# A change to a kernel

A Trainium2 kernel in raw Bass. Each change is traced through the code before it is run; then its result is given, and at the end why.

## The inputs

From the reference program:

~~~python
D_MODEL = 1024
BATCH = 1
SEQ = 256
DEPTH = 1
HEAD_DIM = 64
N_HEADS_A = D_MODEL // (2 * HEAD_DIM)
N_HEADS_B = D_MODEL // (2 * HEAD_DIM)
WIDTH_A = N_HEADS_A * HEAD_DIM
WIDTH_B = N_HEADS_B * HEAD_DIM
MIX_WIDTH = WIDTH_A + WIDTH_B
N_IDX_HEADS = 8
IDX_DIM = 64
TOPK_MAX = 256
D_FF = 2816
N_BUCKETS = 32
MAX_DISTANCE = 128
SPARSE_BLOCK = 32
SB_BLOCK = 128
N_SUBLAYERS = 3
N_MOD = 3 * N_SUBLAYERS
EPS = 1e-6
IN_SIZES = [WIDTH_A, WIDTH_A, WIDTH_A, N_IDX_HEADS * IDX_DIM, IDX_DIM, N_IDX_HEADS,
            WIDTH_B, WIDTH_B, WIDTH_B]
IN_COLS = sum(IN_SIZES)
IN_SPLITS = list(np.cumsum(IN_SIZES)[:-1])
FOURIER_GROUPS = 4
FOURIER_WIDTH = D_MODEL // 2
FOURIER_GROUP_DIM = FOURIER_WIDTH // FOURIER_GROUPS
MLA_HEADS = 8
QK_NOPE_DIM = 64
QK_ROPE_DIM = 32
V_HEAD_DIM = (D_MODEL // 2) // MLA_HEADS
Q_LORA_RANK = 384
KV_LORA_RANK = 256
Q_BLOCK = 128
ROPE_THETA = 10000.0
NORM_EPS = 1e-6
N_ADA = 9
SPLIT_1 = FOURIER_WIDTH
SPLIT_2 = SPLIT_1 + Q_LORA_RANK
def setup_inputs(seed=0):
    out = dict(first_inputs(seed))
    for name, value in second_inputs(seed + 1).items():
        if name != "x":
            out[name + "_2"] = value
    return out
def setup_inputs(seed=0):
    import zlib
    import numpy as np
    out = dict(_drawn_inputs(seed))
    spreads = {}
    factors = {'g_out_a': 5.218,
     'g_out_b': 5.179,
     'ada_b_2': 4.914,
     'ffn1_norm_2': 8.0,
     'mix_norm_2': 8.0,
     'q_norm_2': 8.0,
     'w_q_up_2': 8.0,
     'kv_norm_2': 8.0,
     'w_kv_up_2': 3.713,
     'w_mla_out_2': 3.765,
     'ffn2_norm_2': 55.033,
     'final_norm_2': 8.753}
    for name, (base, spread) in spreads.items():
        noise = np.random.default_rng([zlib.crc32(name.encode()), seed]).standard_normal(out[name].shape)
        drawn = base * np.exp(spread * noise) if base else spread * noise
        out[name] = __import__('jax').numpy.asarray(drawn.astype(out[name].dtype))
    for name, factor in factors.items():
        out[name] = (out[name] * factor).astype(out[name].dtype)
    return out
~~~

## The kernel

This version passes the check below. Parts that the changes do not touch are left out, as marked.

~~~python
from contextlib import ExitStack
import concourse.bass as bass
from concourse import mybir
F32 = mybir.dt.float32
F32R = mybir.dt.float32r
I32 = mybir.dt.int32
ALU = mybir.AluOpType
ACT = mybir.ActivationFunctionType
AX = mybir.AxisListType
P = 128
D = 1024
S = 256
T = S // P
KD = D // P
F = 2816
FC = 256
NC = F // FC
NB = 512
PIECE = 2048
H = 8
DH = 64
Q = 32
CAUSAL = 384
TOPK = 64
# ... lines 25 to 32 left out
SLOT_A, SLOT_B, SLOT_D, SLOT_E = 0, 1, 2, 3
# ... lines 34 to 36 left out
QL, KVL = 384, 256
def program(nc, a, out):
    ctx = ExitStack()
    with ctx:
# ... lines 41 to 46 left out
        nT = sb("nT", [P, KD, S])
# ... lines 48 to 66 left out
        vec_col = sb("vec_col", [P, 2, P])
        mod_col = sb("mod_col", [P, 6, 2, KD])
        c_in = sb("c_in", [P, 2, KD])
        c_act = sb("c_act", [P, 2, KD])
# ... lines 71 to 78 left out
        ps = ctx.enter_context(nc.psum_tensor("ps", [P, 8, NB], F32))
# ... lines 80 to 93 left out
        acc_flat = carve(0, 2 * ADA)
# ... lines 95 to 101 stand in the diff
        gate_folds = vec_rows[:, 1, 2 * Q:4 * Q].rearrange("p (i q) -> p i q", q=Q)
# ... lines 103 to 105 left out
        TQI, TQB, TKB, TKA, TQA = range(5)
# ... lines 107 to 141 left out
        w_used = [sem(f"w_used{s}") for s in range(4)]
# ... lines 143 to 152 left out
        toe_sb = sem("toe_sb")
# ... lines 154 to 160 stand in the diff
        pick_ready = sem("pick_ready")
        folded = sem("folded")
# ... lines 163 to 182 left out
        row_mm, row_silu, row_tr = map(sem, ["row_mm", "row_silu", "row_tr"])
        fsq_done = sem("fsq_done")
        dve_step = sem("dve_step")
        grp_out = sem("grp_out")
# ... lines 187 to 192 left out
        r_mm, r_out, loga_ready, a_exp, a_masked, ob_mm, ob_out = map(
            sem, ["r_mm", "r_out", "loga_ready", "a_exp", "a_masked", "ob_mm", "ob_out"])
        l_mm, l_out, lmax_ready, p_exp, p_tr, pT_out, oa_mm, oa_out = map(
            sem, ["l_mm", "l_out", "lmax_ready", "p_exp", "p_tr", "pT_out", "oa_mm", "oa_out"])
# ... lines 197 to 200 left out
        trig_arg, trig_done, trig_ready = map(sem, ["trig_arg", "trig_done", "trig_ready"])
        lat_sq, lat_ready, lat_tr, lat_out, lat_hi, lat_lo = map(
            sem, ["lat_sq", "lat_ready", "lat_tr", "lat_out", "lat_hi", "lat_lo"])
        up_out, qk_ready, qk_tr, qkT_out = map(sem, ["up_out", "qk_ready", "qk_tr", "qkT_out"])
        ya_out, yb_out = map(sem, ["ya_out", "yb_out"])
        s_mm, smax_ready, s_exp, s_tr, sT_out, om_mm, om_out = map(
            sem, ["s_mm", "smax_ready", "s_exp", "s_tr", "sT_out", "om_mm", "om_out"])
        omT_mm, omT_out, omT_hi, omT_lo = map(sem, ["omT_mm", "omT_out", "omT_hi", "omT_lo"])
# ... lines 209 to 219 stand in the diff
            "F1": (a["w_ffn_gate"][0, 1], a["w_ffn_up"][0, 1], a["w_ffn_down"][0, 1]),
            "F2": (a["ffn1_w_gate_2"][0], a["ffn1_w_up_2"][0], a["ffn1_w_down_2"][0]),
# ... lines 222 to 225 left out
        ada_steps = {
            "F0": [(w1, 2 * D, 3 * D, 0), (w1, 5 * D, 3 * D, 0)],
            "F1": [(w1, 8 * D, D, 0), (w2, 0, 3 * D, 1)],
# ... lines 229 to 237 stand in the diff
            "F2": [(0, 1, 3, 4), (D, 1, 4, 4)],
            "F2 late": [(ADA, 1, 6, 5), (ADA + D, 1, 7, 5)],
# ... lines 240 to 248 left out
        n_gates = {"F0": 0, "F1": 2, "F2": 4, "F3": 5}
# ... lines 250 to 260 stand in the diff
        w_out = a["w_out"][0].rearrange("(k p) n -> p k n", p=P)
        w_out2 = a["w_out_2"][0].rearrange("(k p) n -> p k n", p=P)
        GROUPS1 = [("vb", 3144), ("qi", 1536), ("qb", 2120), ("kb", 2632), ("ka", 512), ("qa", 0), ("va", 1024)]
        KI = 1
# ... lines 265 to 271 left out
        for stage, after in AFTER.items():
# ... lines 273 to 278 left out
        PAIRS = KD // 2
        TRB = {"F0": 0, "M1": 8, "O1": 16, "F1": 20, "F2": 28, "M2": 36, "O2": 44, "F3": 48}
        def raw(s, n=PIECE):
            return e_raw[:, 0:n] if s == SLOT_E else w_raw[:, s, 0:n]
        def hi(s, n=PIECE):
            return e_hi[:, 0:n] if s == SLOT_E else w_hi[:, s, 0:n]
        def lo(s, n=PIECE):
            return e_lo[:, 0:n] if s == SLOT_E else w_lo[:, s, 0:n]
# ... lines 287 to 293 left out
        def gate_up(f, half, c):
            first = isinstance(c, int) and c == 0
            if half:
                if first:
                    return FIRST_B[f], B0[f] if FIRST_B[f] == SLOT_B else D0[f]
                return SLOT_B, c + (B0[f] if FIRST_B[f] == SLOT_B else B0[f] - 1)
            if first:
                return SLOT_E, STAGES.index(f)
            return SLOT_A, c + (A0[f] - 1)
# ... lines 303 to 306 left out
        def piece2(name):
            i = ORDER2.index(name)
# ... lines 309 to 321 stand in the diff
        OUT0 = {"F0": 0, "M1": 3, "F1": 5, "F2": 8, "M2": 11, "F3": 13}
# ... lines 323 to 339 left out
        def _(sp):
# ... lines 341 to 346 left out
            def load(s, use, parts):
                raw_free(s, use)
                for dst, src in parts:
                    sp.dma_start(dst, src).then_inc(raw_loaded[s], 16)
            def load_k4(s, use, src, k0, c0, n, nk=4):
                dst = raw(s, nk * n).rearrange("p (k n) -> p k n", n=n)
                m = nk // 2
                load(s, use, [(dst[:, 0:m], src[:, k0:k0 + m, c0:c0 + n]),
                              (dst[:, m:nk], src[:, k0 + m:k0 + nk, c0:c0 + n])])
            def load_gu(f, half, c):
                wg, wu, _ = ffn_w[f]
                s, use = gate_up(f, half, c)
                dst = raw(s).rearrange("p (k g n) -> p k g n", g=2, n=FC)
                raw_free(s, use)
                for g, w in enumerate((wg, wu)):
                    src = w.rearrange("(k p) n -> p k n", p=P)[:, 4 * half:4 * half + 4, bass.ds(c * FC, FC)]
                    sp.dma_start(dst[:, :, g, :], src).then_inc(raw_loaded[s], 16)
            def load_down(f, c):
                s, use = down_piece(f, c)
                src = ffn_w[f][2].rearrange("(c p) n -> p c n", p=P)
                dst = raw(s).rearrange("p (k n) -> p k n", n=D)
# ... lines 368 to 371 left out
            def load_ada(f, half, j):
# ... lines 373 to 375 left out
                src = w.rearrange("(p j) n -> p j n", j=KD)
                wait(sp, ada_done[half], j + n_ada[f])
                settle(j)
                sp.dma_start(ada_raw[:, half, 0:n], src[:, bass.ds(j, 1), c0:c0 + n].rearrange("p a n -> p (a n)")
                             if not isinstance(j, int) else src[:, j, c0:c0 + n]).then_inc(ada_loaded[half], 16)
            def ffn_loads(f, next_e, next_b):
                if f != "F0":
# ... lines 383 to 390 stand in the diff
                    load_ada(f, 0, c - 1)
# ... lines 392 to 412 left out
            sp.dma_start(c_in[:, 0, :], a["c"].rearrange("a (p j) -> (a p) j", j=KD)).then_inc(c_loaded, 16)
            sp.dma_start(c_in[:, 1, :], a["c_2"].rearrange("a (p j) -> (a p) j", j=KD)).then_inc(c_loaded, 16)
            sp.dma_start(rel_in[0:BUCKETS, :], a["rel_bias"]).then_inc(rel_loaded, 16)
            sp.dma_start(onehot[0:BUCKETS, :], a["onehot"]).then_inc(rel_loaded, 16)
# ... lines 417 to 434 stand in the diff
            sp.dma_start(toe_dram.rearrange("(p n) -> p n", p=P), toe_bc.rearrange("p h n -> p (h n)"))\
# ... lines 436 to 438 left out
            def load2(name):
# ... lines 440 to 444 left out
                elif what == "q_up":
                    dst = raw(s, 3 * QL).rearrange("p (k n) -> p k n", n=QL)
                    src = a["w_q_up_2"][0].rearrange("(k p) n -> p k n", p=P)[:, :, h * QL:(h + 1) * QL]
# ... lines 448 to 450 left out
                else:
# ... lines 452 to 477 stand in the diff
            sp.dma_start(dft[:], a["dft_s"].rearrange("(k p) n -> p k n", p=P)).then_inc(dft_loaded, 16)
            sp.dma_start(dftd[:], a["dft_d"].rearrange("p (k n) -> p k n", n=P)).then_inc(dft_loaded, 16)
            wkv = a["w_kv_up_2"][0].rearrange("(k p) n -> p k n", p=P)
            dst = raw(SLOT_D).rearrange("p (k n) -> p k n", n=D)
# ... lines 482 to 569 left out
        def _(act):
            copy = lambda o, i: act.activation(o, i, ACT.Copy)
            def split_hi(s, use, n=PIECE):
                act.wait_ge(raw_loaded[s], use * 32 + 32)
                wait(act, w_used[s], use)
                copy(hi(s, n), raw(s, n)).then_inc(hi_ready[s], 1)
# ... lines 576 to 582 left out
            def norm_hi(f, t, pairs):
                for j in pairs:
                    act.wait_ge(n_ready, 2 * (TRB[f] + PAIRS * t + j + 1))
                    cols = slice(t * P, (t + 1) * P)
                    copy(nT_hi[:, 2 * j:2 * j + 2, cols], nT[:, 2 * j:2 * j + 2, cols]).then_inc(n_hi, 1)
# ... lines 588 to 592 left out
            def boundary(stage, then=lambda: None):
# ... lines 594 to 598 left out
                    output_squares(stage, 1)
# ... lines 600 to 608 stand in the diff
                i = FFN.index(f) * NC
                split_hi(*down_piece(f, c - 1))
                if isinstance(c, int) and c == 1:
                    act.wait_ge(row_tr, FFN.index(f) + 1)
# ... lines 613 to 623 left out
                if not (isinstance(c, int) and c == NC - 1):
# ... lines 625 to 631 stand in the diff
            def ffn(f, next_e=None, next_b=None, n=PIECE):
# ... lines 633 to 671 left out
            def transposed_group(g, i):
                used(act, piece1(0, g))
                for b in range(2):
                    copy(qkT[:, i, 2 * b:2 * b + 2, :],
                         ps[:, 2 * (g % 2) + b, :].rearrange("p (k n) -> p k n", n=S)).then_inc(grp_out, 1)
            def row_group(g, i):
                used(act, piece1(0, g))
                for t in range(T):
                    copy(v_row[:, i, t, :], ps[:, 2 * (g % 2) + t, :]).then_inc(grp_out, 1)
            def out_squares(half, i):
                for t in range(T):
# ... lines 683 to 685 left out
            split_hi(*ki_piece, KD * 72)
# ... lines 687 to 732 stand in the diff
            for h in range(H):
# ... lines 734 to 738 left out
                copy(e_sb[:, h, :], ps[:, 6 + h % 2, 0:CAUSAL]).then_inc(pT_out, 1)
# ... lines 740 to 845 left out
        def _(dve):
            steps = [0]
            def link(ins):
                steps[0] += 1
                ins.then_inc(dve_step, 1)
                dve.wait_ge(dve_step, steps[0])
            def split_lo(s, use, n=PIECE):
                dve.wait_ge(hi_ready[s], use + 1)
                dve.tensor_tensor(lo(s, n), raw(s, n), hi(s, n).bitcast(F32), ALU.subtract).then_inc(lo_ready[s], 1)
            def norm_row(f, t):
                rms_ready(dve, f"{f} {t}")
                dve.tensor_scalar(y_row[:, t, :], x_res[:, t, :], stat[:, 8 + t:9 + t], None, ALU.mult).then_inc(y_ready, 1)
            def norm_cols(f, t, pair):
                cols = mod_col[:, NORM[f]]
                dve.wait_ge(n_tr, TRB[f] + PAIRS * t + pair + 1)
                for i in range(2):
                    k = 2 * pair + i
                    dve.tensor_scalar(nT[:, k, t * P:(t + 1) * P], ps[:, norm_bank(f, t, pair), i * P:(i + 1) * P],
                                      cols[:, 0, k:k + 1], cols[:, 1, k:k + 1], ALU.mult, ALU.add).then_inc(n_ready, 1)
            def norm_lo(f, t, pair):
                k, c = slice(2 * pair, 2 * pair + 2), slice(t * P, (t + 1) * P)
                dve.wait_ge(n_hi, TRB[f] + PAIRS * t + pair + 1)
                dve.tensor_tensor(nT_lo[:, k, c], nT[:, k, c], nT_hi[:, k, c].bitcast(F32), ALU.subtract).then_inc(n_lo, 1)
            def fold(acc, at, dst):
                return dve.tensor_reduce(dst, acc[:, at:at + D].rearrange("p (r q) -> p r q", q=Q), AX.X, ALU.add,
                                         apply_transpose=True)
            def fold_all(group):
                f = group.split()[0]
                for half in range(len(ada_steps[f])):
                    dve.wait_ge(ada_done[half], n_ada[f] + KD)
                for i, (at, *_) in enumerate(fold_cols.get(group, [])):
                    last = fold(acc_flat, at, folds[:, i, :])
                for i in fold_gates.get(group, []):
                    last = fold(acc_flat, gates[f][i][0], gate_folds[:, i, :])
                last.then_inc(folded, 1)
# ... lines 881 to 970 left out
            def updated(stage, t):
                if stage in POST:
                    rms_ready(dve, f"post {stage} {t}")
                    dve.scalar_tensor_tensor(x_res[:, t, :], y_row[:, t, :], stat[:, 10 + t:11 + t], x_res[:, t, :],
                                             ALU.mult, ALU.add).then_inc(h_done, 1)
                else:
# ... lines 977 to 987 stand in the diff
                    updated(stage, 1)
                    return
# ... lines 990 to 1012 stand in the diff
                    dve.tensor_copy(vec_col[:, b, 0:VECS[b]], ps[:, 7, b * P:b * P + VECS[b]]).then_inc(vec_ready, 1)
# ... lines 1014 to 1017 left out
            link(dve.tensor_reduce(pick[:, 0:Q], ident[:].rearrange("p (r q) -> p q r", q=Q), AX.X, ALU.add))
# ... lines 1019 to 1047 stand in the diff
            norm_lo("F0", 0, 1)
            split_lo(*gate_up("F0", 1, 0))
# ... lines 1050 to 1053 left out
            for pair in range(1, PAIRS):
                norm_cols("F0", 1, pair)
                norm_lo("F0", 1, pair - 1)
# ... lines 1057 to 1072 stand in the diff
                    link(dve.scalar_tensor_tensor(ki2[:, t, half * DH:(half + 1) * DH], kw_row[:, t, 0:DH], stat[:, 14 + t:15 + t],
                                                  gki[:], ALU.mult, ALU.mult))
            dve.sem_inc(ki_ready, 1)
# ... lines 1076 to 1083 stand in the diff
                    cols = slice(0, S) if t else slice(S, CAUSAL)
                    w = wi[:, t * H + h:t * H + h + 1]
# ... lines 1086 to 1091 left out
            def topk(first, last):
                for r in range(first, last):
                    for t in (1, 0):
                        cols = slice(0, S) if t else slice(S, CAUSAL)
                        src = score if r == 0 else work
                        dve.max(stat[:, 48 + 8 * t:56 + 8 * t], src[:, cols]).then_inc(top_found, 1)
                    for t in (1, 0):
                        cols = slice(0, S) if t else slice(S, CAUSAL)
                        src = score if r == 0 else work
                        dve.wait_ge(top_found, 2 * r + 2 - t)
# ... lines 1102 to 1135 stand in the diff
                dve.sem_inc(l_out, 1)
# ... lines 1137 to 1140 left out
                dve.sem_inc(lmax_ready, 1)
# ... lines 1142 to 1148 stand in the diff
                link(dve.tensor_scalar(v, v, stat[:, 12 + t:13 + t], None, ALU.mult))
# ... lines 1150 to 1355 left out
        def _(pe):
# ... lines 1357 to 1360 left out
            def weights(s, use):
                pe.wait_ge(lo_ready[s], use + 1)
# ... lines 1363 to 1427 left out
            def last_downs(f):
                i = FFN.index(f) * NC
                (s0, use0), (s1, use1) = down_piece(f, NC - 2), down_piece(f, NC - 1)
                for t in range(T):
# ... lines 1432 to 1436 left out
                    if t:
                        last.then_inc(w_used[s0], 1)
                    weights(s1, use1)
                    pe.wait_ge(ht_lo, NC + i)
                    for n in range(2):
# ... lines 1442 to 1456 stand in the diff
                    for t in range(T):
                        last = pe.transpose(ps[:, 0, j * S + t * P:j * S + (t + 1) * P], h_act[:, t, j * P:(j + 1) * P], ident[:])
                last.then_inc(row_tr, 1)
            def sum_folds(f):
                pe.wait_ge(folded, FOLDS.index(f) + 1)
                n = len(fold_cols.get(f, []))
                if n:
                    last = pe.matmul(ps[:, fold_bank(f), 0:n * Q], pick,
                                     folds[:, 0:n, :].rearrange("p n r -> p (n r)"), start=True, stop=True)
                for i in fold_gates.get(f, []):
# ... lines 1467 to 1476 stand in the diff
                body(f, NC - 2, end=lambda: sum_folds(f))
# ... lines 1478 to 1488 left out
            for b in range(2):
# ... lines 1490 to 1511 stand in the diff
            def group_half(g, half, first_norm=None):
                s, use = piece1(half, g)
                weights(s, use)
                col_group(s, half, 2 * (g % 2), first_norm, 1 if g >= KI else 0).then_inc(w_used[s], 1)
            def value_half(g, half):
                s, use = piece1(half, g)
                weights(s, use)
                row_group(s, [ps[:, 2 * (g % 2) + t, :] for t in range(T)], NB, None, 4 * half,
# ... lines 1520 to 1541 stand in the diff
            for t in range(T):
# ... lines 1543 to 1548 stand in the diff
            for h in range(H):
# ... lines 1550 to 1552 left out
                k = kiT[DH * (h % 2):DH * (h % 2) + DH, :]
# ... lines 1554 to 1561 stand in the diff
            group_half(3, 0)
# ... lines 1563 to 1565 left out
            for h in range(H):
# ... lines 1567 to 1572 left out
                pe.matmul(ps[:, 4 + h % 4, S:CAUSAL], k[:, P:S], q[:, P:S], start=True, stop=True,
                          skip_group_check=True).then_inc(z_mm, 1)
# ... lines 1575 to 1579 left out
            for h in range(H):
                if h >= 4:
                    pe.wait_ge(r_out, h - 3)
                else:
                    pe.wait_ge(z_out, h + 5)
                b = ps[:, 4 + h % 4, :]
# ... lines 1586 to 1603 stand in the diff
                o = [ps[:, 2 + t, h * DH:(h + 1) * DH] for t in range(T)]
# ... lines 1605 to 1650 left out
            for t in range(T):
                for n, (s, use) in enumerate((out1[0, 0], out1[0, 1])):
                    weights(s, use)
                    row_group(s, banks[n], NB, None, 0, stop=True, tiles=(t,)).then_inc(w_used[s] if t else out_bank, 1)
            ffn("F1")
            ffn("F2")
            def half2(name, n, banks, first_norm=None):
                s, use = piece2(name)
                h = int(name[-1])
# ... lines 1660 to 1673 stand in the diff
            pe.wait_ge(gate_small, n_gates["F3"])
# ... lines 1675 to 1856 left out
~~~

## The check

Each version is built for the chip and then run in the instruction-level simulator with its race detector on. The run must end, and the outputs must be finite and agree with the reference within bounds. A version can fail by a data race, a semaphore race, a deadlock, NaN or inf, wrong values, a read of memory that it has not written, or a refusal by the build. The simulator fills memory that was never written with NaN and refuses most reads of bytes that still belong to an earlier tile.

## Change 1, to the kernel above

~~~diff
--- before.py
+++ after.py
@@ -95,7 +95,7 @@
         ada_raw = carve(2 * ADA, 2, ADA)
         last_gain = carve(4 * ADA, D)
         e_raw = carve(4 * ADA, PIECE)
-        first_acc = nT[:, 0:D // S, :].rearrange("p k n -> p (k n)")
+        first_acc = nT[:, 0:2 * D // S, :].rearrange("p k n -> p (k n)")
         first_raw = carve(2 * ADA, 3, 2 * D)
         pick = carve(18688, P)
         folds = carve(18688 + P, 4, Q)
@@ -154,7 +154,7 @@
         toe_stored = sem("toe_stored")
         bias_loaded = sem("bias_loaded")
         rel_ready = sem("rel_ready")
-        first_sum, scale_mm = map(sem, ["first_sum", "scale_mm"])
+        first_sum, shift_mm, last_row = map(sem, ["first_sum", "shift_mm", "last_row"])
         first_loaded = [sem(f"first_loaded{s}") for s in range(3)]
         ada_loaded = [sem(f"ada_loaded{s}") for s in range(2)]
         ada_done = [sem(f"ada_done{s}") for s in range(2)]
@@ -209,11 +209,11 @@
         top_found, top_taken, o_ready, ob_ready = map(sem, ["top_found", "top_taken", "o_ready", "ob_ready"])
         SMALL = 16 * 13
         VECS = (104, 101)
-        A0 = {"F0": 0, "M1": NC, "F1": NC + 8, "F2": 2 * NC + 8, "M2": 3 * NC + 8, "F3": 3 * NC + 19}
-        B0 = {"F0": 0, "M1": NC, "F1": NC + 9, "F2": 2 * NC + 8, "M2": 3 * NC + 8, "F3": 3 * NC + 20}
-        D0 = {"F0": 0, "M1": NC - 1, "F1": NC, "F2": 2 * NC, "M2": 3 * NC - 1, "F3": 3 * NC}
+        A0 = {"F0": 0, "M1": NC, "F1": NC + 6, "F2": 2 * NC + 6, "M2": 3 * NC + 6, "F3": 3 * NC + 17}
+        B0 = {"F0": 0, "M1": NC, "F1": NC + 6, "F2": 2 * NC + 6, "M2": 3 * NC + 6, "F3": 3 * NC + 18}
+        D0 = {"F0": 0, "M1": NC - 1, "F1": NC + 5, "F2": 2 * NC + 4, "M2": 3 * NC + 3, "F3": 3 * NC + 4}
         STAGES = ["F0", "M1", "F1", "F2", "M2", "F3"]
-        FIRST_B = {"F0": SLOT_B, "F1": SLOT_D, "F2": SLOT_B, "F3": SLOT_D}
+        FIRST_B = {"F0": SLOT_B, "F1": SLOT_B, "F2": SLOT_B, "F3": SLOT_D}
         FFN = ["F0", "F1", "F2", "F3"]
         ffn_w = {
             "F0": (a["w_ffn_gate"][0, 0], a["w_ffn_up"][0, 0], a["w_ffn_down"][0, 0]),
@@ -229,9 +229,10 @@
             "F2": [(w2, 3 * D, 3 * D, 1), (w2, 6 * D, 2 * D, 1)],
             "F3": [(w2, 8 * D, D, 1)],
         }
-        FOLDS = ["start", "F0", "F0 late", "F1", "F2", "F2 late", "F3"]
+        FOLDS = ["shift", "scale", "F0", "F0 late", "F1", "F2", "F2 late", "F3"]
         fold_cols = {
-            "start": [(0, 0, 0, 0)],
+            "shift": [(0, 0, 0, 0)],
+            "scale": [(0, 0, 1, 0)],
             "F0": [(D, 0, 3, 1), (2 * D, 0, 4, 1)],
             "F0 late": [(4 * D, 0, 6, 2), (5 * D, 0, 7, 2)],
             "F1": [(ADA, 1, 0, 3), (ADA + D, 1, 1, 3)],
@@ -250,11 +251,12 @@
         n_vecs = {"F0": 4, "F1": 7, "F2": 8, "F3": 9}
         gate_uses = {"F0": (0, 1), "M1": (1, 1), "F1": (0, 2), "F2": (0, 3), "M2": (1, 2), "F3": (0, 4)}
         def fold_bank(group):
-            return 1 if group == "start" else (7 if group.endswith("late") else 3)
+            return 1 if group in ("shift", "scale") else (7 if group.endswith("late") else 3)
         def gate_bank(group):
             return 6 if group.endswith("late") else 2
         n_ada = {"F0": 0, "F1": 8, "F2": 16, "F3": 24}
-        FIRST = [(0, 0), (0, 1), (1, 0), (0, 2), (1, 1), (0, 3), (1, 2), (1, 3)]
+        FIRST = [(0, 0), (0, 1), (0, 2), (0, 3), (1, 0), (1, 1), (1, 2), (1, 3)]
+        ON_PE = 2
         gain_at = {1: (0, 80), 2: (0, 88), 3: (1, 72), 4: (1, 80), 5: (1, 88)}
         w_in = a["w_in"][0].rearrange("(k p) n -> p k n", p=P)
         w_in2 = a["w_in_2"][0].rearrange("(k p) n -> p k n", p=P)
@@ -309,13 +311,17 @@
             if i == 0:
                 return SLOT_E, STAGES.index("M2")
             return (SLOT_B, B0["M2"] + i // 2) if i % 2 else (SLOT_A, A0["M2"] + i // 2 - 1)
+        SEQ1 = [(0, 0), (1, 0), "ki"] + [(half, g) for g in range(1, 7) for half in (1, 0)] + ["out 1 0", "out 1 1", "out 0 0", "out 0 1"]
+        SLOTS1 = [SLOT_E, SLOT_B] + [(SLOT_A, SLOT_D, SLOT_B)[i % 3] for i in range(len(SEQ1) - 2)]
+        def seq1(what):
+            i = SEQ1.index(what)
+            s = SLOTS1[i]
+            base = {SLOT_A: A0["M1"], SLOT_B: B0["M1"], SLOT_D: D0["M1"], SLOT_E: STAGES.index("M1")}[s]
+            return s, base + SLOTS1[:i].count(s)
         def piece1(half, g):
-            if half:
-                return SLOT_B, B0["M1"] + g
-            return (SLOT_E, STAGES.index("M1")) if g == 0 else (SLOT_A, A0["M1"] + g - (1 if g < KI else 0))
-        ki_piece = SLOT_A, A0["M1"] + KI - 1
-        out1 = {(1, 0): (SLOT_B, B0["M1"] + 7), (1, 1): (SLOT_D, D0["M1"]),
-                (0, 0): (SLOT_A, A0["M1"] + 7), (0, 1): (SLOT_B, B0["M1"] + 8)}
+            return seq1((half, g))
+        ki_piece = seq1("ki")
+        out1 = {(h, n): seq1(f"out {h} {n}") for h in range(2) for n in range(2)}
         kv_up = SLOT_D, D0["M2"]
         def used(e, piece):
             e.wait_ge(w_used[piece[0]], piece[1] + 1)
@@ -383,8 +389,8 @@
                     load_gu(f, 0, 1)
                 load_gu(f, 1, 1)
                 if f == "F0":
-                    sp.wait_ge(first_sum, 4)
-                    sp.wait_ge(scale_mm, 4)
+                    sp.wait_ge(first_sum, KD - 2)
+                    sp.wait_ge(shift_mm, 2)
                 wait(sp, h_done, 2 * NORM[f])
                 def chunk(c):
                     load_down(f, c - 1)
@@ -417,18 +423,27 @@
             src = w1.rearrange("(p j) n -> p j n", j=KD)
             def load_first(i):
                 if i >= 3:
-                    m, q = FIRST[i - 3]
-                    sp.wait_ge(scale_mm if m else first_sum, q + 1)
+                    j = i - 3
+                    if j in (2, 3):
+                        sp.wait_ge(shift_mm, j - 1)
+                    else:
+                        sp.wait_ge(first_sum, j + 1 if j < 2 else j - 1)
                 m, q = FIRST[i]
-                sp.dma_start(first_raw[:, i % 3, :].rearrange("p (j n) -> p j n", n=D), src[:, 2 * q:2 * q + 2, m * D:(m + 1) * D])\
-                    .then_inc(first_loaded[i % 3], 16)
+                if i < KD - 1:
+                    sp.dma_start(first_raw[:, i % 3, :].rearrange("p (j n) -> p j n", n=D), src[:, 2 * q:2 * q + 2, m * D:(m + 1) * D])\
+                        .then_inc(first_loaded[i % 3], 16)
+                    return
+                for row in range(2):
+                    sp.dma_start(first_raw[:, i % 3, row * D:(row + 1) * D], src[:, 2 * q + row, m * D:(m + 1) * D])\
+                        .then_inc(last_row if row else first_loaded[i % 3], 16)
             for i in range(3):
                 load_first(i)
             for t in range(T):
                 sp.dma_start(x_res[:, t, :], a["x"][0, t * P:(t + 1) * P, :]).then_inc(x_loaded, 16)
-            for i in range(3, KD):
+            for i in range(3, KD - 1):
                 load_first(i)
             load_gu("F0", 0, 0)
+            load_first(KD - 1)
             load_gu("F0", 1, 0)
             load_gu("F0", 0, 1)
             sp.wait_ge(toe_sb, H)
@@ -452,26 +467,22 @@
                     w = a["w_fourier_out_2" if what == "fourier" else "w_mla_out_2"][0]
                     load_k4(s, use, w.rearrange("(k p) n -> p k n", p=P), 0, h * NB, NB)
             ffn_loads("F0", lambda: group1(0, 0), lambda: group1(0, 1))
+            dst = raw(ki_piece[0], KD * 72).rearrange("p (k n) -> p k n", n=72)
+            load(*ki_piece, [(dst[:, 4 * j:4 * j + 4], w_in[:, 4 * j:4 * j + 4, 2048:2120]) for j in range(2)])
             for i in range(1, len(GROUPS1)):
-                if i == KI:
-                    dst = raw(SLOT_A, KD * 72).rearrange("p (k n) -> p k n", n=72)
-                    load(*ki_piece, [(dst[:, 4 * j:4 * j + 4], w_in[:, 4 * j:4 * j + 4, 2048:2120]) for j in range(2)])
                 for half in (1, 0):
                     group1(i, half)
-                if i == KI:
-                    load_k4(*out1[1, 1], w_out, 4, NB, NB)
                 if i == KI + 1:
                     sp.wait_ge(n_lo, TRB["M1"] + 2 * PAIRS)
                     pitch = H * CAUSAL
                     for h in range(H):
                         skew = bass.AP(toe_dram.tensor, toe_dram.offset + h * CAUSAL + P - 1, [[pitch - 1, P], [1, S]])
                         sp.dma_start(bias[:, h, :], skew).then_inc(bias_loaded, 16)
-            load_k4(*out1[1, 0], w_out, 4, 0, NB)
-            load_k4(*out1[0, 0], w_out, 0, 0, NB)
-            load_k4(*out1[0, 1], w_out, 0, NB, NB)
-            load_gu("F1", 1, 0)
+            for h, n in ((1, 0), (1, 1), (0, 0), (0, 1)):
+                load_k4(*out1[h, n], w_out, 4 * h, n * NB, NB)
             sp.wait_ge(oa_mm, 1)
             load_gu("F1", 0, 0)
+            load_gu("F1", 1, 0)
             ffn_loads("F1", lambda: load_gu("F2", 0, 0), lambda: load_gu("F2", 1, 0))
             ffn_loads("F2", lambda: load2("q 0"), lambda: load2("q 1"))
             sp.wait_ge(h_done, 2 * NORM["M2"])
@@ -600,9 +611,9 @@
                 if f == "end":
                     norm_square(f, 1)
                     return
-                norm_hi(f, 0, range(3))
+                norm_hi(f, 0, range(1))
                 norm_square(f, 1)
-                norm_hi(f, 0, range(3, PAIRS))
+                norm_hi(f, 0, range(1, PAIRS))
                 then()
                 norm_hi(f, 1, range(PAIRS))
             def body(f, c, extra=None):
@@ -625,7 +636,7 @@
                     split_hi(*gate_up(f, 1, c + 1))
             def row_silu_out(f):
                 i = FFN.index(f)
-                act.wait_ge(row_mm, i + 1)
+                act.wait_ge(row_mm, STAGES.index(f) + 1)
                 act.activation(sil[:, 0, :], ps[:, 0, 0:FC], ACT.Silu).then_inc(row_silu, 1)
                 used(act, gate_up(f, 1, 0))
                 act.activation(sil[:, 1, :], ps[:, 1, 0:FC], ACT.Silu).then_inc(silu_done, 1)
@@ -687,46 +698,47 @@
             split_hi(*piece1(1, 1))
             row_group(0, 1)
             split_hi(*piece1(0, 1))
-            split_hi(*out1[1, 1])
             split_hi(*piece1(1, 2))
+            split_hi(*piece1(0, 2))
             transposed_group(1, TQI)
-            split_hi(*piece1(0, 2))
+            split_hi(*piece1(1, 3))
             for h in range(H):
                 act.wait_ge(idx_mm, h + 1)
                 if h >= 4:
                     act.wait_ge(idx_acc, 2 * (h - 3))
                 act.activation(relu[:, h % 4, :], ps[:, 4 + h % 4, 0:CAUSAL], ACT.Relu).then_inc(idx_relu, 1)
-            split_hi(*piece1(1, 3))
+            split_hi(*piece1(0, 3))
             transposed_group(2, TQB)
-            split_hi(*piece1(0, 3))
             split_hi(*piece1(1, 4))
+            split_hi(*piece1(0, 4))
             transposed_group(3, TKB)
+            split_hi(*piece1(1, 5))
+            split_hi(*piece1(0, 5))
             for h in range(H):
                 act.wait_ge(z_mm, h + 1)
                 act.activation(z_sb[:, h, :], ps[:, 4 + h % 4, 0:CAUSAL], ACT.Copy, scale=DH ** -0.5).then_inc(z_out, 1)
-            split_hi(*piece1(0, 4))
             act.wait_ge(z_out, H)
             act.activation(e_sb[:], z_sb[:], ACT.Abs).then_inc(z_ln, 1)
             act.wait_ge(z_ln, 1)
             act.activation(e_sb[:], e_sb[:], ACT.Exp, scale=-1.0).then_inc(z_ln, 1)
-            split_hi(*piece1(1, 5))
             act.wait_ge(z_ln, 2)
             act.activation(e_sb[:], e_sb[:], ACT.Ln, bias=1.0).then_inc(z_ln, 1)
             transposed_group(4, TKA)
-            split_hi(*piece1(0, 5))
             split_hi(*piece1(1, 6))
+            split_hi(*piece1(0, 6))
             transposed_group(5, TQA)
-            split_hi(*piece1(0, 6))
+            split_hi(*out1[1, 0])
             act.wait_ge(loga_ready, 1)
             act.activation(z_sb[:], z_sb[:], ACT.Exp).then_inc(a_exp, 1)
             for h in range(H):
+                if h == 4:
+                    split_hi(*out1[1, 1])
                 for t in range(T):
                     act.wait_ge(lmax_ready, h + 1)
                     cols = slice(0, S) if t else slice(S, CAUSAL)
                     act.activation(u_sb[:, h, cols], u_sb[:, h, cols], ACT.Exp,
                                    bias=stat[:, 16 + 2 * h + t:17 + 2 * h + t],
                                    accum_out=trig[:, 0, t, h:h + 1]).then_inc(p_exp, 1)
-            split_hi(*out1[1, 0])
             act.wait_ge(ob_out, T)
             out_squares(1, 0)
             row_group(6, 0)
@@ -977,11 +989,11 @@
                     dve.tensor_tensor(x_res[:, t, :], x_res[:, t, :], y_row[:, t, :], ALU.add).then_inc(h_done, 1)
             def boundary(stage, next_b=None):
                 f = AFTER[stage]
+                if next_b:
+                    split_lo(*next_b)
                 gated(stage, 0, 0)
                 link(gated(stage, 0, 1))
                 updated(stage, 0)
-                if next_b:
-                    split_lo(*next_b)
                 gated(stage, 1, 0)
                 if f == "end":
                     link(gated(stage, 1, 1))
@@ -990,23 +1002,19 @@
                 norm_row(f, 0)
                 link(gated(stage, 1, 1))
                 norm_cols(f, 0, 0)
-                norm_cols(f, 0, 1)
+                updated(stage, 1)
                 norm_lo(f, 0, 0)
-                norm_lo(f, 0, 1)
-                norm_cols(f, 0, 2)
-                updated(stage, 1)
-                norm_lo(f, 0, 2)
+                for pair in (1, 2):
+                    norm_cols(f, 0, pair)
+                    norm_lo(f, 0, pair)
+                norm_row(f, 1)
                 norm_cols(f, 0, 3)
                 norm_lo(f, 0, 3)
-                norm_row(f, 1)
                 norm_cols(f, 1, 0)
-                norm_cols(f, 1, 1)
-                norm_lo(f, 1, 0)
-                norm_cols(f, 1, 2)
-                norm_lo(f, 1, 1)
-                norm_cols(f, 1, 3)
-                norm_lo(f, 1, 2)
-                norm_lo(f, 1, 3)
+                for pair in range(1, PAIRS):
+                    norm_cols(f, 1, pair)
+                    norm_lo(f, 1, pair - 1)
+                norm_lo(f, 1, PAIRS - 1)
             def vectors():
                 dve.wait_ge(vec_tr, 1)
                 for b in range(2):
@@ -1019,29 +1027,42 @@
             dve.tensor_copy(pick[:, Q:P].rearrange("p (r q) -> p r q", q=Q),
                             pick[:, 0:Q].rearrange("p (o q) -> p o q", o=1).broadcast_to([P, P // Q - 1, Q])).then_inc(pick_ready, 1)
             dve.wait_ge(c_ready, 1)
-            for i, (m, q) in enumerate(FIRST):
-                if m:
-                    continue
-                dve.wait_ge(first_loaded[i % 3], 16 * (i // 3 + 1))
-                if q == 0:
-                    link(dve.tensor_scalar(first_acc, first_raw[:, i % 3, 0:D], c_act[:, 0, 0:1], None, ALU.mult))
-                else:
-                    dve.wait_ge(first_sum, q)
-                    link(dve.scalar_tensor_tensor(first_acc, first_raw[:, i % 3, 0:D], c_act[:, 0, 2 * q:2 * q + 1], first_acc,
-                                                  ALU.mult, ALU.add))
-                dve.scalar_tensor_tensor(first_acc, first_raw[:, i % 3, D:2 * D], c_act[:, 0, 2 * q + 1:2 * q + 2], first_acc,
-                                         ALU.mult, ALU.add).then_inc(first_sum, 1)
-                if q == 2:
-                    vectors()
-                    for t in range(T):
-                        norm_row("F0", t)
-            dve.wait_ge(first_sum, 4)
+            def first_piece(i, acc):
+                m, q = FIRST[i]
+                done = i if i < 2 else i - 2
+                for row in range(2):
+                    if i == KD - 1 and row:
+                        dve.wait_ge(last_row, 16)
+                    else:
+                        dve.wait_ge(first_loaded[i % 3], 16 * (i // 3 + 1))
+                    src, c = first_raw[:, i % 3, row * D:(row + 1) * D], c_act[:, 0, 2 * q + row:2 * q + row + 1]
+                    if q == 0 and row == 0:
+                        link(dve.tensor_scalar(acc, src, c, None, ALU.mult))
+                        continue
+                    if row == 0:
+                        dve.wait_ge(first_sum, done)
+                    last = dve.scalar_tensor_tensor(acc, src, c, acc, ALU.mult, ALU.add)
+                    if row == 0:
+                        link(last)
+                last.then_inc(first_sum, 1)
+            first_piece(0, first_acc[:, 0:D])
+            first_piece(1, first_acc[:, 0:D])
+            dve.wait_ge(first_sum, 2)
             fold(first_acc, 0, folds[:, 0, :]).then_inc(folded, 1)
-            mods_out("start")
+            vectors()
+            for t in range(T):
+                norm_row("F0", t)
+            first_piece(4, first_acc[:, D:2 * D])
+            mods_out("shift")
+            dve.wait_ge(shift_mm, 2)
+            link(dve.tensor_tensor(mod_col[:, 0, 1, :], ps[:, 0, 0:KD], mod_col[:, 0, 1, :], ALU.add))
+            first_piece(5, first_acc[:, D:2 * D])
+            first_piece(6, first_acc[:, D:2 * D])
             split_lo(*gate_up("F0", 0, 0))
-            dve.wait_ge(scale_mm, 4)
-            link(dve.tensor_tensor(mod_col[:, 0, 0, :], ps[:, 0, 0:KD], vec_col[:, 0, KD:2 * KD], ALU.add))
-            link(dve.scalar_tensor_tensor(mod_col[:, 0, 0, :], mod_col[:, 0, 0, :], 1.0, vec_col[:, 0, 72:72 + KD], ALU.add, ALU.mult))
+            first_piece(7, first_acc[:, D:2 * D])
+            dve.wait_ge(first_sum, KD - 2)
+            fold(first_acc, D, folds[:, 0, :]).then_inc(folded, 1)
+            mods_out("scale")
             norm_cols("F0", 0, 0)
             norm_cols("F0", 0, 1)
             norm_lo("F0", 0, 0)
@@ -1057,16 +1078,17 @@
             norm_lo("F0", 1, PAIRS - 1)
             ffn("F0", piece1(0, 0))
             boundary("F0", piece1(1, 0))
-            fold_all("F0 late")
             split_lo(*ki_piece, KD * 72)
             split_lo(*piece1(1, 1))
+            fold_all("F0 late")
+            split_lo(*piece1(0, 1))
             used(dve, ki_piece)
             for t in range(T):
                 link(dve.tensor_copy(kw_row[:, t, :], ps[:, 4 + t, 0:72]))
                 link(dve.tensor_scalar(wi[:, t * H:(t + 1) * H], kw_row[:, t, 64:72], (H * DH) ** -0.5, None, ALU.mult))
             link(dve.scalar_tensor_tensor(ki2[:, :, 0:DH], kw_row[:, :, 0:DH], 1.0 / DH, kw_row[:, :, 0:DH], ALU.mult, ALU.mult))
             dve.tensor_reduce(stat[:, 12:14], ki2[:, :, 0:DH], AX.X, ALU.add).then_inc(ki_sq, 1)
-            split_lo(*piece1(0, 1))
+            split_lo(*piece1(1, 2))
             rms_ready(dve, "index keys")
             for t in range(T):
                 for half in range(2):
@@ -1076,8 +1098,8 @@
             dve.wait_ge(ki_tr, 1)
             dve.tensor_copy(kiT[:], ps[:, 4, 0:S]).then_inc(kiT_ready, 1)
             outs("F0 late")
-            split_lo(*out1[1, 1])
-            split_lo(*piece1(1, 2))
+            split_lo(*piece1(0, 2))
+            split_lo(*piece1(1, 3))
             for h in range(H):
                 dve.wait_ge(idx_relu, h + 1)
                 for t in (1, 0):
@@ -1102,34 +1124,34 @@
                         dve.match_replace(out=work[:, cols], in_to_replace=stat[:, 48 + 8 * t:56 + 8 * t],
                                           in_values=src[:, cols], imm_value=DONE).then_inc(top_taken, 1)
                     dve.wait_ge(top_taken, 2 * r + 2)
-            split_lo(*piece1(0, 2))
+            split_lo(*piece1(0, 3))
             dve.wait_ge(score_causal, 1)
-            topk(0, 3)
-            split_lo(*piece1(1, 3))
-            topk(3, 6)
-            split_lo(*piece1(0, 3))
-            topk(6, TOPK // 8)
+            topk(0, 2)
+            split_lo(*piece1(1, 4))
+            topk(2, 5)
+            split_lo(*piece1(0, 4))
+            topk(5, TOPK // 8)
             dve.tensor_scalar(work[:], work[:], DONE, OFF, ALU.not_equal, ALU.mult).then_inc(sel_ready, 1)
-            split_lo(*piece1(1, 4))
+            split_lo(*piece1(1, 5))
             dve.wait_ge(bias_loaded, 16 * H)
             dve.wait_ge(mask_ready, 1)
             for cols, src in ((slice(0, S), bias[:, :, :]), (slice(S, CAUSAL), bias[:, :, P:S])):
                 w = work[:, cols]
                 n = w.shape[1]
                 link(dve.tensor_tensor(u_sb[:, :, cols], src, w.rearrange("p (o n) -> p o n", o=1).broadcast_to([P, H, n]), ALU.add))
-            split_lo(*piece1(0, 4))
-            split_lo(*piece1(1, 5))
+            split_lo(*piece1(0, 5))
             dve.wait_ge(z_ln, 3)
             dve.scalar_tensor_tensor(e_sb[:], z_sb[:], 0.0, e_sb[:], ALU.max, ALU.add).then_inc(u_ready, 1)
-            split_lo(*piece1(0, 5))
             split_lo(*piece1(1, 6))
+            split_lo(*piece1(0, 6))
             for h in range(H):
                 dve.wait_ge(r_mm, h + 1)
                 dve.tensor_tensor(z_sb[:, h, :], z_sb[:, h, :], ps[:, 4 + h % 4, 0:CAUSAL], ALU.subtract).then_inc(r_out, 1)
             dve.wait_ge(r_out, H)
             dve.tensor_scalar(z_sb[:], z_sb[:], 0.0, None, ALU.min).then_inc(loga_ready, 1)
-            split_lo(*piece1(0, 6))
             for h in range(H):
+                if h == 4:
+                    split_lo(*out1[1, 0])
                 dve.wait_ge(l_mm, h + 1)
                 link(dve.scalar_tensor_tensor(u_sb[:, h, :], ps[:, 4 + h % 4, 0:CAUSAL], DH ** -0.5, u_sb[:, h, :],
                                               ALU.mult, ALU.add))
@@ -1142,7 +1164,7 @@
             for t in range(T):
                 dve.wait_ge(ob_mm, 1)
                 dve.tensor_copy(y_row[:, t, NB:2 * NB], ps[:, 2 + t, :]).then_inc(ob_out, 1)
-            split_lo(*out1[1, 0])
+            split_lo(*out1[1, 1])
             rms_ready(dve, "M1 out b")
             for t in range(T):
                 v = y_row[:, t, NB:2 * NB]
@@ -1442,15 +1464,19 @@
                         for j in range(2):
                             last = down_tile(s1, nT_hi, nT_lo, t, j, n, False, j == 1)
                         last.then_inc(w_used[s1] if t and n else out_bank, 1)
-            def first_rows(f, t):
-                for half in range(2):
-                    s, use = gate_up(f, half, 0)
-                    weights(s, use)
-                    last = row_group(s, [ps[:, 0, :], ps[:, 1, :]], NB, f, 4 * half, start=(half == 0), stop=(half == 1), tiles=(t,))
-                    if t:
-                        last.then_inc(w_used[s], 1)
-                if t == 0:
-                    last.then_inc(row_mm, 1)
+            def first_rows(f, pieces, n, banks):
+                for t in range(T):
+                    if f != "F0" and t == 0:
+                        norm_transposes(f, t)
+                    for half, (s, use) in enumerate(pieces):
+                        weights(s, use)
+                        last = row_group(s, [ps[:, b, 0:n] for b in banks], n, f, 4 * half, start=(half == 0), stop=(half == 1), tiles=(t,))
+                        if t:
+                            last.then_inc(w_used[s], 1)
+                        elif half == 0:
+                            norm_transposes(f, 1)
+                    if t == 0:
+                        last.then_inc(row_mm, 1)
             def row_transposes(f):
                 pe.wait_ge(h_ready, NC * FFN.index(f) + 1)
                 for j in range(2):
@@ -1467,10 +1493,7 @@
                     last = pe.matmul(ps[0:Q, gate_bank(f), i * Q:(i + 1) * Q], gate_folds[:, i, :], pick[:, 0:Q], start=True, stop=True)
                 last.then_inc(fold_mm, 1)
             def ffn(f):
-                for t in range(T):
-                    if f != "F0" or t:
-                        norm_transposes(f, t)
-                    first_rows(f, t)
+                first_rows(f, [gate_up(f, half, 0) for half in range(2)], NB, (0, 1))
                 body(f, 1, mid=lambda: row_transposes(f))
                 with pe.Fori(2, NC - 2) as c:
                     body(f, c)
@@ -1490,22 +1513,23 @@
                 last = pe.transpose(ps[:, 7, b * P:b * P + VECS[b]], vec_rows[0:VECS[b], b, :], ident[0:VECS[b], 0:VECS[b]])
             last.then_inc(vec_tr, 1)
             pe.wait_ge(vec_ready, 2)
-            def scale_piece(q):
-                i = FIRST.index((1, q))
+            def shift_piece(i):
+                m, q = FIRST[i]
                 pe.wait_ge(first_loaded[i % 3], 16 * (i // 3 + 1))
                 for row in range(2):
                     for k in range(KD):
                         at = row * D + k * P
                         last = pe.matmul(ps[:, 0, k:k + 1], first_raw[:, i % 3, at:at + P], c_act[:, 0, 2 * q + row:2 * q + row + 1],
-                                         start=(q == 0 and row == 0 and k == 0), stop=(q == 3 and row == 1), skip_group_check=True)
-                last.then_inc(scale_mm, 1)
+                                         start=(i == ON_PE and row == 0 and k == 0), stop=(i == ON_PE + 1 and row == 1),
+                                         skip_group_check=True)
+                last.then_inc(shift_mm, 1)
             pe.wait_ge(c_ready, 1)
-            for q in range(3):
-                scale_piece(q)
+            shift_piece(2)
+            shift_piece(3)
+            pe.wait_ge(pick_ready, 1)
+            sum_folds("shift")
             norm_transposes("F0", 0)
-            pe.wait_ge(pick_ready, 1)
-            sum_folds("start")
-            scale_piece(3)
+            sum_folds("scale")
             ffn("F0")
             def group_free(g):
                 wait(pe, grp_out, 2 * (g - 1))
@@ -1520,22 +1544,14 @@
                           start=(half == 1), stop=(half == 0)).then_inc(w_used[s], 1)
             def head(i, h):
                 return qkT[DH * (h % 2):DH * (h % 2) + DH, i, h // 2, :]
-            for t in range(T):
-                norm_transposes("M1", t)
-                order = (0, 1) if t == 0 else (1, 0)
-                for n, half in enumerate(order):
-                    s, use = piece1(half, 0)
-                    weights(s, use)
-                    last = row_group(s, [ps[:, b, :] for b in range(T)], NB, "M1", 4 * half, start=(n == 0), stop=(n == 1), tiles=(t,))
-                    if t:
-                        last.then_inc(w_used[s], 1)
+            first_rows("M1", [piece1(half, 0) for half in range(2)], NB, (0, 1))
             weights(*ki_piece)
             for k in range(KD):
                 for t in range(T):
                     last = mm3(ps[:, 4 + t, 0:72], nT_hi[:, k, t * P:(t + 1) * P], nT_lo[:, k, t * P:(t + 1) * P],
-                               hi(SLOT_A)[:, k * 72:(k + 1) * 72], lo(SLOT_A)[:, k * 72:(k + 1) * 72],
+                               hi(ki_piece[0])[:, k * 72:(k + 1) * 72], lo(ki_piece[0])[:, k * 72:(k + 1) * 72],
                                start=(k == 0), stop=(k == KD - 1))
-            last.then_inc(w_used[SLOT_A], 1)
+            last.then_inc(w_used[ki_piece[0]], 1)
             sum_folds("F0 late")
             group_half(1, 1)
             pe.wait_ge(ki_ready, 1)
@@ -1543,6 +1559,8 @@
                 last = pe.transpose(ps[:, 4, t * P:(t + 1) * P], ki2[:, t, :], ident[:])
             last.then_inc(ki_tr, 1)
             group_half(1, 0)
+            group_free(2)
+            group_half(2, 1)
             pe.wait_ge(kiT_ready, 1)
             pe.wait_ge(gate_small, n_gates["F1"])
             pe.wait_ge(grp_out, 4)
@@ -1554,8 +1572,6 @@
                 pe.matmul(ps[:, 4 + h % 4, 0:S], q[:, P:S], k, start=True, stop=True, skip_group_check=True)
                 pe.matmul(ps[:, 4 + h % 4, S:CAUSAL], q[:, 0:P], k[:, 0:P], start=True, stop=True,
                           skip_group_check=True).then_inc(idx_mm, 1)
-            group_free(2)
-            group_half(2, 1)
             group_half(2, 0)
             group_free(3)
             group_half(3, 1)
@@ -1586,18 +1602,21 @@
                 pe.matmul(b[:, 0:CAUSAL], tri[:], e_sb[:, h, :], start=True, stop=False, skip_group_check=True)
                 pe.matmul(b[:, P:S], ones[:], e_sb[:, h, S:CAUSAL], start=False, stop=True,
                           skip_group_check=True).then_inc(r_mm, 1)
+            def logits(heads):
+                for h in heads:
+                    if h >= 4:
+                        pe.wait_ge(l_out, h - 3)
+                    else:
+                        pe.wait_ge(r_out, h + 5)
+                    q, k = head(TQA, h), head(TKA, h)
+                    pe.matmul(ps[:, 4 + h % 4, 0:S], q[:, P:S], k, start=True, stop=True, skip_group_check=True)
+                    pe.matmul(ps[:, 4 + h % 4, S:CAUSAL], q[:, 0:P], k[:, 0:P], start=True, stop=True,
+                              skip_group_check=True).then_inc(l_mm, 1)
             pe.wait_ge(grp_out, 12)
-            for h in range(H):
-                if h >= 4:
-                    pe.wait_ge(l_out, h - 3)
-                else:
-                    pe.wait_ge(r_out, h + 5)
-                q, k = head(TQA, h), head(TKA, h)
-                pe.matmul(ps[:, 4 + h % 4, 0:S], q[:, P:S], k, start=True, stop=True, skip_group_check=True)
-                pe.matmul(ps[:, 4 + h % 4, S:CAUSAL], q[:, 0:P], k[:, 0:P], start=True, stop=True,
-                          skip_group_check=True).then_inc(l_mm, 1)
+            logits(range(4))
             group_free(6)
             value_half(6, 1)
+            logits(range(4, H))
             pe.wait_ge(a_masked, 2)
             for h in range(H):
                 v = [v_row[:, 1, s, h * DH:(h + 1) * DH] for s in range(2)]
@@ -1660,14 +1679,7 @@
                 weights(s, use)
                 row_group(s, [ps[:, b, 0:n] for b in banks], n, first_norm, 4 * h, start=(h == 0), stop=(h == 1))\
                     .then_inc(w_used[s], 1)
-            for t in range(T):
-                norm_transposes("M2", t)
-                for h in range(2):
-                    s, use = piece2(f"q {h}")
-                    weights(s, use)
-                    last = row_group(s, [ps[:, b, 0:QL] for b in range(T)], QL, "M2", 4 * h, start=(h == 0), stop=(h == 1), tiles=(t,))
-                    if t:
-                        last.then_inc(w_used[s], 1)
+            first_rows("M2", [piece2(f"q {h}") for h in range(2)], QL, (0, 1))
             sum_folds("F2 late")
             for h in range(2):
                 half2(f"kv {h}", KVL + ROPE, (2, 3))
~~~

### Trace

1. The hunks, in order.
- `first_acc` grows from `nT[:, 0:4, :]` to `nT[:, 0:8, :]`.
- `scale_mm` becomes `shift_mm` and `last_row` is new.
- `A0`, `B0`, `D0` and `FIRST_B["F1"]` are renumbered.
- `"start"` splits into folds `"shift"` and `"scale"`, both in PSUM bank 1; `FIRST` is reordered.
- `piece1`, `ki_piece` and `out1` now come from `SEQ1`/`SLOTS1`, over slots E, B, A, D.
- SP: `ffn_loads` waits, `load_first`, the M1 load order, the first F1 loads.
- ACT: `norm_hi` ranges, the `row_mm` count, the order of the M1 splits.
- DVE: `boundary`, `first_piece`, the order of the M1 `split_lo` calls.
- PE: `first_rows` takes pieces and is shared by the FFNs, M1 and M2; `shift_piece`; `group_half(2, 1)` moves up; `logits` is split around `value_half(6, 1)`.

2. `first_acc`: D is 1024 and S is 256, so 2*D//S = 8, all of `nT`, 2048 columns. The scale sum uses columns 1024..2047. Could `norm_cols` overwrite it early? `fold(first_acc, D, ...)` and `mods_out("scale")` precede `norm_cols("F0", 0, 0)` on DVE, and PE needs that fold's `folded` before `sum_folds("scale")`. The body of `mods_out` is left out, so its wait is not visible; the DVE order is.

3. The first pieces. Piece i uses slot i % 3.
- DVE takes pieces 0, 1, giving `first_sum` 1, 2, then pieces 4, 5, 6, 7, giving 3, 4, 5, 6. PE takes pieces 2, 3, giving `shift_mm` 1, 2.
- Load 3 waits for `first_sum` 1, load 4 for 2, loads 5 and 6 for `shift_mm` 1 and 2, load 7 for `first_sum` 3. Each matches the reader of the old contents of that slot.
- Piece 4 has q = 0. Row 0 is a linked `tensor_scalar`; row 1 accumulates. Piece 5 waits for `done` = 3, piece 7 for 5.
- Piece 7 is in slot 1: `first_loaded[1]` reaches 48 with row 0, and row 1 has `last_row` 16.
- The ada loads, which share the carved range, wait for `first_sum` 6 and `shift_mm` 2. These counts close.

4. Bank 0 for the shift: `start` is true only at i == 2, row 0, k == 0, and `stop` comes at i == 3, row 1. By the Trainium skill's PSUM page a starting matmul clears the bits of its whole bank for the written quadrants, so columns 1 to 7 overwrite and then accumulate. DVE reads after `shift_mm` 2. PE writes bank 0 again in `first_rows("F0")`; its F0 norm input is made by DVE after that read. Is `folds[:, 0, :]` overwritten while PE reads it? `mods_out("shift")` stands between the folds, with its wait in left-out lines.

5. `mods_out("scale")` replaces the printed gain code for norm 0. `gain_at` has keys 1 to 5 only. Whether `mods_out` looks up key 0 is in left-out lines. This stays open and cannot carry the verdict.

6. Slot counts. `SEQ1` has 3 + 12 + 4 = 19 entries.
- A: ki, (1,2), (0,3), (1,5), (0,6), out 0 0, six uses, 11 to 16.
- D: (1,1), (0,2), (1,4), (0,5), out 1 0, out 0 1, six uses, 10 to 15.
- B: (1,0), (0,1), (1,3), (0,4), (1,6), out 1 1, six uses, 11 to 16.
- F1 starts at A 17, B 17, D 16, as `NC + 6`, `NC + 6`, `NC + 5` say. F1 uses B eleven times, giving 28 = 2 * NC + 6. D moves by 10 to 26 = 2 * NC + 4, then 36 = 3 * NC + 3, and one `kv_up` gives 37.
The numbering closes.

7. Load order against use: SP loads ki, (1,1), (0,1), (1,2), (0,2) and so on. ACT and DVE split in the same order, and PE consumes ki, (1,1), (0,1), (1,2), then the index products, then (0,2). ACT's split of (1,2) needs `w_used[A]` 12, given by the ki matmuls, whose lo half DVE makes earlier. No cycle shows here.

8. `row_mm`: `first_rows` increments it once per stage at t == 0. F0, M1, F1 give 1, 2, 3, and `STAGES.index(f) + 1` is 1 for F0 and 3 for F1. This closes.

9. `first_rows` for M1. The removed code had `order = (0, 1) if t == 0 else (1, 0)`, so at t = 1 half 0 ran last. The new loop is `for half, (s, use) in enumerate(pieces)` for both t. Run by hand:
- t = 0: half 0 (slot E) and half 1 (slot B) into bank 0, then `row_mm`.
- t = 1: half 0 (slot E) into bank 1 with `start`; its last matmul does `last.then_inc(w_used[s], 1)` on `w_used[E]`, use 1, reaching 2. Then half 1 (slot B) accumulates into bank 1 with `stop` and increments `w_used[B]` from 11 to 12.
So `w_used[E]` reaches 2 while bank 1 has only half of its contraction.

10. Who reads banks 0 and 1 after group 0? ACT's `row_group(0, 1)`, unchanged: `used(act, piece1(0, g))`, then `copy(v_row[:, i, t, :], ps[:, 2 * (g % 2) + t, :])` for t = 0, 1. With g = 0 the banks are 0 and 1. `piece1(0, 0)` is (SLOT_E, 1), so `used` waits for `w_used[E]` >= 2. That is met at the end of half 0 of t = 1, before half 1.

11. Is there another wait that covers half 1? The calls on ACT before `row_group(0, 1)` are `split_hi(*ki_piece, KD * 72)` and `split_hi(*piece1(1, 1))`. They wait on slots A and D: `raw_loaded`, and `w_used[A]` 11 and `w_used[D]` 10, which F0's pieces meet. Slot B's next split, `piece1(0, 1)`, waits for `w_used[B]` 12, but it is issued after `row_group`. `norm_hi` for t = 1 orders ACT's production of the input before PE, not PE's output before ACT. Nothing orders the copy of bank 1 after half 1's matmuls.

12. The collision: ACT reads bank 1 in all quadrants while PE writes it. The Trainium skill's PSUM page says two engines on one bank and quadrant at once raise a collision and that the reader mostly gets wrong data; even without overlap the copy could take a half-contracted `vb` row. Bank 0 is complete, so only t = 1 is exposed.

13. FFN users of `first_rows` are different: `row_silu_out` reads bank 1 after `used(act, gate_up(f, 1, 0))`, the half that is last there. M2's readers are left out; its old order was already 0, 1 for both t.

14. The remaining places: `group_half(2, 1)` waits for `group_free(2)`, so for `grp_out` 2 from that same `row_group`; banks 0 and 1 are then free. `logits(range(4, H))` after `value_half(6, 1)` keeps its `l_out` waits. Neither is earlier than the M1 fault.

15. Weighing: the certain fault is the unordered ACT read of bank 1 in M1, present on every schedule because the only wait is on slot E. Wrong `vb` values would follow, but the race detector should meet the access first. The `gain_at` question of step 5 is possible only. The forecast is a data race between PE's half 1 accumulation and ACT's `row_group(0, 1)`.

Verdict before the run: it fails with a data race (chance of passing: 4 in 100).

### Result

The version failed with a data race.

~~~text
PsumBankConflict: PSUM bank conflict (core 0): Activation READ(ps) and the earlier PE WRITE(ps) both use PSUM bank 1, partitions 0-31, and nothing orders them: the earlier instruction is PE instruction #1402 and engine Activation is only synchronized with PE instructions through #1390.
Prior Instruction I-3908 :  PE Matmult out=[dt.float32@ps_set+512:[[4096, 128], [1, 512]]] in=[dt.float32r@w_hi_set+3584:[[6144, 128], [1, 512]], dt.float32r@nT_lo_set+1920:[[2048, 128], [1, 128]]] start_tensor_calc=False stop_tensor_calc=True tile_size=(128, 128) tile_position=(0, 0)  update:S[w_used1]++1
Current Instruction I-972 : ACT Activation out=[dt.float32@arena_set+6656:[[18944, 128], [1, 512]]] in=[dt.float32@ps_set+512:[[4096, 128], [1, 512]], 0, 1, 0] func=ActivationFunctionType.Copy  update:S[grp_out]++1
~~~

## Trying a fix

Steps 9 to 11 found this fault. PE #1402 updates `w_used1`, slot B, and its operands are the last k of half 1 at t = 1. Activation is synchronized only through #1390, where `w_used[E]` rose. The copy needs the slot B wait when g is 0.

~~~diff
--- before.py
+++ after.py
@@ -687,5 +687,5 @@
                          ps[:, 2 * (g % 2) + b, :].rearrange("p (k n) -> p k n", n=S)).then_inc(grp_out, 1)
             def row_group(g, i):
-                used(act, piece1(0, g))
+                used(act, piece1(0 if g else 1, g))
                 for t in range(T):
                     copy(v_row[:, i, t, :], ps[:, 2 * (g % 2) + t, :]).then_inc(grp_out, 1)
~~~

For g = 0, ACT now waits for `w_used[B]` 12, raised by half 1's last matmul at t = 1, so both banks are complete and ordered. Group 6 keeps its wait, as half 0 is last there. PE needs only splits and norms that ACT issued earlier, so no cycle is expected. Later increments of B follow the counted one on PE. The remaining risk is a later fault in the reordered M1, M2 or left-out lines. Chance of passing: 80 in 100.

The patched version passed the check.

The pass bears out that group 0's copy of bank 1 had to come after half 1's last matmul, which slot B's wait ensures; on a chip the patched version was not run. It cures the race. Bank 0 is complete after t = 0, yet its copy now also waits for half 1 of t = 1, so that overlap is given up; no part of the change is. That `w_used[E]` rose at #1390 rests on the left-out `mm3`, likely three matmuls per tile. No hunk was tested alone.

## Why change 1 failed

The rule is the code's own semaphore order: a reader of a PSUM bank must be ordered after the last matmul whose result it is to read there, in this kernel by a wait that counts that matmul's increment or that of a later matmul or transpose of PE, or through a chain of waits. Before the change, `order = (0, 1) if t == 0 else (1, 0)` made half 0 last at t = 1, so the wait on slot E covered bank 1. A chip could be harmed too (not run): the Trainium skill's PSUM page says colliding readers mostly get wrong data.

The trace in hindsight. The forecast was right, and steps 9 to 11 decided it. The recount agrees: 19 entries in `SEQ1`, six uses each of A, D and B, `w_used[B]` from 11 to 12, `grp_out` 2 in step 14.

Steps 2, 4 and 5 leaned on the left-out `mods_out`, and step 13 on M2's left-out readers; each said so. The patched version keeps those parts, so its pass settles, in the simulator only, the open doubts about norm 0's gain, about reuse of `folds[:, 0, :]` and about M2's readers.

To carry over. When a change reorders the accumulating halves of a matmul group, check that each reader of the PSUM bank is still ordered after the last matmul of the half that now comes last; a wait that counts only the increment of the half that used to come last no longer ensures it.
